# A change to a kernel

A Trainium2 kernel in raw Bass. Each change is traced through the code before it is run; then its result is given, and at the end why.

## The inputs

From the reference program:

~~~python
D_MODEL = 1024
BATCH = 1
SEQ = 256
DEPTH = 2
N_MIXERS = 2
N_MOBA = (DEPTH + 1) // 2
N_GDN = DEPTH // 2
MOBA_HEAD_DIM = 128
MOBA_HEADS = D_MODEL // MOBA_HEAD_DIM
MOBA_WIDTH = MOBA_HEADS * MOBA_HEAD_DIM
MOBA_BLOCK = 256
MOBA_TOP_K = 3
MOBA_Q_CHUNK = 64
MOBA_IN = 4 * MOBA_WIDTH
GDN_HEAD_DIM = 128
GDN_HEADS = D_MODEL // GDN_HEAD_DIM
GDN_WIDTH = GDN_HEADS * GDN_HEAD_DIM
GDN_CONV = 4
GDN_CHUNK = 64
GDN_IN = 4 * GDN_WIDTH + 2 * GDN_HEADS
DEEPNORM_ALPHA = (2.0 * DEPTH) ** 0.25
DEEPNORM_BETA = (8.0 * DEPTH) ** -0.25
LN_EPS = 1e-5
RMS_EPS = 1e-6
L2_EPS = 1e-6
ADA_INIT_SCALE = 0.1
NEG = -1e30
DEPTH_2 = 1
F32 = jnp.float32
EPS = 1e-6
MEM_LEN = 256
GRID_W = 64
CONV_W = 3
ML_HEADS = 4
ML_HEAD_DIM = 128
ML_WIDTH = ML_HEADS * ML_HEAD_DIM
ML_CHUNK = 64
NA_HEADS = 8
NA_HEAD_DIM = 64
NA_WIDTH = NA_HEADS * NA_HEAD_DIM
NA_WIN_ROWS_MAX = 8
NA_WIN_COLS = 16
XA_HEADS = 4
XA_HEAD_DIM = 128
XA_WIDTH = XA_HEADS * XA_HEAD_DIM
N_BRANCHES = 3
D_FF = 2816
def setup_inputs(seed=0):
    out = dict(first_inputs(seed))
    for name, value in second_inputs(seed + 1).items():
        if name != "x":
            out[name + "_2"] = value
    return out
def setup_inputs(seed=0):
    import zlib
    import numpy as np
    out = dict(_drawn_inputs(seed))
    spreads = {}
    factors = {'ln_g': 3.083,
     'gdn_norm_w': 25.836,
     'b_ml_igate_2': 64.0,
     'b_ml_conv_2': 21.582,
     'ml_norm_g_2': 19.131,
     'na_rpb_2': 28.637,
     'mem_norm_g_2': 8.0,
     'b_merge_gate_2': 8.0,
     'b_ffn_conv_2': 20.674,
     'ln_b': 4.091,
     'ffn_norm_g_2': 5.72}
    for name, (base, spread) in spreads.items():
        noise = np.random.default_rng([zlib.crc32(name.encode()), seed]).standard_normal(out[name].shape)
        drawn = base * np.exp(spread * noise) if base else spread * noise
        out[name] = __import__('jax').numpy.asarray(drawn.astype(out[name].dtype))
    for name, factor in factors.items():
        out[name] = (out[name] * factor).astype(out[name].dtype)
    return out
~~~

## The kernel

This version passes the check below. Parts that the changes do not touch are left out, as marked.

~~~python
from contextlib import ExitStack
import numpy as np
import concourse.bass as bass
from concourse import mybir
F32 = mybir.dt.float32
F32R = mybir.dt.float32r
ALU = mybir.AluOpType
ACT = mybir.ActivationFunctionType
X = mybir.AxisListType.X
P = 128
D = 1024
KT = D // P
S = 256
NEG = -1e30
DEPTH = 2
ALPHA = (2.0 * DEPTH) ** 0.25
LN_EPS = 1e-5
EPS = 1e-6
FF = 2816
# ... lines 20 to 26 stand in the diff
RAW = 4
ADA = 48
STAGES = [("moba_in", 32), ("moba_out", 8), ("gdn_in", 32), ("gdn_out", 8),
          ("mem_kv", 8), ("w_in", 32), ("merge", 24), ("branch", 12), ("w_out", 8), ("ffn_up", 44),
          ("ffn_down", FT)]
FIRST = {}
_n = 0
for _name, _count in STAGES:
    FIRST[_name] = _n
# ... lines 36 to 42 stand in the diff
LOADED["moba_in"] = MIXED - 2 * 12
STRIDE = {n: 8 if n == "moba_in" else 4 for n in FIRST}
STEP = {n: 2 if n == "moba_in" else 1 for n in FIRST}
COUNT = dict(STAGES)
def place(name, n):
    if name == "moba_in" and n < ROWS:
        return n
    if name == "moba_in" and n < 12:
        return OPENED[n - ROWS]
    if name == "moba_in" and n >= 28:
        return PLAIN + n - 28
    return LOADED[name] + STRIDE[name] * (n // GROUP) + STEP[name] * (n % GROUP)
PARAMS = [("c", 8), ("ada_b", 48), ("ln_g", 16), ("ln_b", 16), ("gdn_conv", 96), ("gdn_norm", 1),
          ("ml_conv", 24), ("ml_conv_b", 8), ("ml_norm", 4), ("mix_norm", 8), ("mem_norm", 8),
          ("merge_b", 24), ("ffn_norm", 8), ("ffn_conv", 66), ("ffn_conv_b", 22),
          ("a_log", 1), ("dt_bias", 1), ("b_ig", 1), ("b_fg", 1)]
PCOL = {}
_n = 0
for _name, _count in PARAMS:
    PCOL[_name] = _n
# ... lines 63 to 69 stand in the diff
    CCOL[_name] = _n
    _n += _count
NCONST = _n
ML_ROWS = 36
PAIRS = [("na", h) for h in range(0, 8, 2)] + [("xa", h) for h in range(0, 4, 2)]
def build(nc, io):
    ctx = ExitStack()
    with ctx:
        _program(nc, io, ctx)
def _program(nc, io, ctx):
    def sb(name, shape, dt=F32):
        return ctx.enter_context(nc.sbuf_tensor(name, shape, dt))
# ... lines 82 to 109 left out
    def sem(name):
        name = shared.get(name, name)
        if name not in sems:
            sems[name] = ctx.enter_context(nc.semaphore(name))
        return sems[name]
    def after(name, n):
        return sem(name), n + start.get(name, 0)
# ... lines 117 to 123 left out
    SPARE = (FT - KT) * S
    core_a = nc.alloc_sbuf_tensor_at("core_a", [P, SPARE], F32, offset=in_hi_end - 4 * SPARE)
    core_b = nc.alloc_sbuf_tensor_at("core_b", [P, SPARE], F32, offset=in_lo_end - 4 * SPARE)
# ... lines 127 to 139 left out
    cs_wide = sb("cs_wide", [P, KT, 32])[:]
# ... lines 141 to 146 left out
    ps = ctx.enter_context(nc.psum_tensor("ps", [P, 8, 512], F32))
    def area(at, *shape, of=work):
        v = of[:, at:at + int(np.prod(shape))]
        return v.rearrange("p (a b) -> p a b", a=shape[0]) if len(shape) == 2 else v
# ... lines 151 to 154 left out
    gdn_wg = area(0, KT, 40, of=late_tiles)
    ml_wg = area(320, KT, 64 + ML_ROWS, of=late_tiles)
    sq_of = {"ln0": proj[:, 24:32, :], "mem": sq, "ln1": sq, "mix": sq, "ffn": sq}
    h_t = area(2048, KT, S)
    vnat = [area(3072, 512, of=part) for part in (core_a, core_b)]
# ... lines 160 to 163 left out
    bias = [area(2048 + 512 * n, 2, S, of=part) for part in (core_a, core_b) for n in range(2)]
# ... lines 165 to 170 left out
    gsq = area(4096, 4, S)
    kv_flat = memkv[:].rearrange("p a b -> p (a b)")
    vnat_flat = mem_vnat[:].rearrange("p a b -> p (a b)")
    moba_vnat = area(0, 2, D, of=kv_flat)
    lg["moba"] = [area(512 * n, 2, S, of=vnat_flat) for n in range(2)]
    pt["moba"] = area(4096, 2, S)
    gated = [area(4608, S), area(4864, S)]
    HEADS, MATS, C = 8, 16, 64
    lt, aqk = area(0, MATS, P), area(2048, MATS, P)
    dec = [area(2048 + 512 * g, 4, P) for g in range(4)]
    kdg = area(0, MATS, P, of=kv_flat)
    qg = area(0, HEADS, P, of=vnat_flat)
# ... lines 183 to 188 stand in the diff
    tt_full = proj[:, 16:24, :].rearrange("p a (m c) -> p (a m) c", c=P)
    ct = area(0, MATS, C, of=core_b)
    pm = area(2048, MATS, C, of=core_a)
    u0, wn = ([area(1024 * n + 512 * p, 4, P) for p in range(2)] for n in range(2))
    s1, v1 = ([area(1024 * n + 512 * p, 4, P, of=core_b) for p in range(2)] for n in range(2))
    osq = [area(2048, 4, S, of=core_b), area(4096, 4, S)]
    ffn_size = area(3072, S)
    flat_proj = proj[:].rearrange("p a b -> p (a b)")
    ada_in = [area(2048 * n, PAIR * D, of=part) for n, part in
# ... lines 198 to 203 stand in the diff
    ident = consts[:, CCOL["ident"]:CCOL["ident"] + P]
    ones = consts[:, CCOL["one"]:CCOL["one"] + P]
    def pick(t, n):
        a = CCOL["pick"] + 15 - t
        return consts[:, a:a + n]
    def param(name, k=0, n=1, rows_=P):
        return params[0:rows_, PCOL[name] + k:PCOL[name] + k + n]
    def parity(n):
        return consts[:, CCOL["parity"] + n:CCOL["parity"] + n + 1]
    def strip(name, qt):
        a = CCOL[name] + P * (1 - qt)
        return consts[:, a:a + S]
    def half(bank, k):
        return ps[:, bank, k * S:(k + 1) * S]
    def flat(t):
        return t.rearrange("p a b -> p (a b)")
# ... lines 220 to 223 left out
    loaded, hi_done, lo_done, unit_done, taken = (sem(n) for n in
# ... lines 225 to 229 left out
    def _(sp):
        sp.dma_start(params[:], io["params"]).then_inc(sem("params_in"), 16)
        def load(g, src, i=None):
# ... lines 233 to 236 left out
            if i is not None or g >= 2:
                sp.wait_ge(sem(f"slot_in{(g - 2) % RAW}"), at * 16 + 16 * ((g - 2) // RAW + 1))
                sp.sem_inc(loaded, 1)
# ... lines 240 to 252 left out
        def landed(g):
            sp.wait_ge(sem(f"slot_in{g % RAW}"), 16 * (g // RAW + 1))
            sp.sem_inc(loaded, 1)
# ... lines 256 to 299 left out
        for g in (125, 126):
            sp.wait_ge(sem(f"slot_in{g % RAW}"), 16 * (g // RAW + 1))
            sp.sem_inc(loaded, 1)
# ... lines 303 to 308 left out
    def _(pe):
        def unit(u, tag=None, base=0, bank=None):
# ... lines 311 to 316 left out
            mm.then_inc(unit_done, 1)
# ... lines 318 to 342 left out
        def low_tiles(tag, base=0):
            for u in range(GROUP):
# ... lines 345 to 349 left out
                mm.then_inc(unit_done, 1)
# ... lines 351 to 388 left out
        def value_tile(k, bank, base=0):
            cols = slice((k % 2) * 512, (k % 2 + 1) * 512)
# ... lines 391 to 394 left out
            if k % 2:
                mm.then_inc(unit_done, 1)
# ... lines 397 to 403 left out
        def moba_attention(beside):
# ... lines 405 to 415 left out
            for h in range(8):
# ... lines 417 to 428 left out
                pe.wait_ge(taken, all_taken("moba_in", 28 + 4 * (h // 4)))
# ... lines 430 to 437 left out
        def pair_attention(pairs, beside):
# ... lines 439 to 455 left out
            def turned(i, e):
# ... lines 457 to 494 left out
            turned(0, 0)
            beside(2)
            turned(0, 1)
            beside(3)
            both_products(0)
            for i in range(1, len(pairs)):
# ... lines 501 to 503 left out
                turned(i, 0)
                beside(4 * i + 1)
                turned(i, 1)
# ... lines 507 to 516 left out
        def ada_products(p):
# ... lines 518 to 520 left out
            for k in range(KT):
                q = 32 * (k % 4)
                mm = pe.matmul(ps[q:q + 32, 4 + p % 2, 0:S], cs_wide[:, k, :], ada_in[p][:, k * S:(k + 1) * S],
# ... lines 524 to 533 left out
        def first_out(u):
            return half(u % GROUP, u // GROUP)
        def start_row(k, units):
            pe.wait_ge(lo_done, place("moba_in", k) + 1)
            pe.wait_ge(*after("in0_hi", k + 1))
            slot = k % GROUP
            for u in units:
                pe.matmul(first_out(u), w_hi[:, slot, u * P:(u + 1) * P], in_hi[:, k, :],
                          start=(k == 0 and u < GROUP), stop=False)
                pe.matmul(first_out(u), w_lo[:, slot, u * P:(u + 1) * P], in_hi[:, k, :], start=False, stop=False)
            pe.wait_ge(*after("in0_lo", k + 1))
            for u in units:
# ... lines 546 to 556 stand in the diff
        for k in range(KT - 1):
            ada_products(k + 1)
# ... lines 559 to 567 stand in the diff
            unit(n % GROUP)
        project("moba_in", None, first_group=3, groups=3)
        def moba_values(n):
            b, j = divmod(n, GROUP)
            pe.wait_ge(lo_done, place("moba_in", 24 + n) + 1)
            if j == 0:
                pe.wait_ge(taken, all_taken("moba_in", 22 + 2 * b))
            value_piece(j, 2 * b)
        moba_values(0)
        pe.wait_ge(*after("consts_in", 16))
        pe.wait_ge(lo_done, MIXED)
        add_partitions(range(0, 1), "mod_gate")
# ... lines 580 to 583 left out
        opened = {7: (0, 1), 9: (2,), 12: (3,)}
# ... lines 585 to 597 left out
        def beside_moba(n):
            for k in value_tiles.get(n, ()):
                if k == 0:
                    pe.wait_ge(taken, all_taken("moba_in", 24))
                if k % 2 == 0:
                    pe.wait_ge(lo_done, place("moba_in", 28 + k // 2) + 1)
                value_tile(k, 2)
            for u in opened.get(n, ()):
                pe.wait_ge(lo_done, place("moba_out", u) + 1)
                pe.wait_ge(taken, all_taken("moba_in", 28 if u < 2 else 32))
# ... lines 608 to 615 left out
        for u in range(GROUP):
# ... lines 617 to 619 left out
            low_part(u, 7).then_inc(unit_done, 1)
        pe.wait_ge(*after("moba_out", 8))
        project_short("moba_out", None, base=8, first=4)
        def sum_total(out, tag, rest, name, summed=KT - 1, before_last=None):
            pe.wait_ge(*after(f"{tag}_total", summed - 1))
            pe.matmul(out, ones, stat[:, 0, :], start=True, stop=False)
            for k in range(summed, KT):
                if k == KT - 1 and before_last:
                    before_last()
                src, ready = rest(k)
# ... lines 630 to 635 left out
        def late_products(p):
            pe.wait_ge(sem("late_in"), 16 * 4)
            for k in range(KT):
                q = 32 * (k % 4)
                mm = pe.matmul(ps[q:q + 32, (6, 4)[p // 2], (p % 2) * S:(p % 2 + 1) * S], cs_wide[:, k, :],
# ... lines 641 to 669 left out
        def z_unit(n):
# ... lines 671 to 677 left out
            mm.then_inc(unit_done, 1)
# ... lines 679 to 700 left out
        def spread_decay():
            pe.wait_ge(*after("gdn_spread_rows", 4))
            for m in range(2):
                for g in range(4):
                    own = slice(32 * g, 32 * g + 8)
# ... lines 706 to 744 left out
        for b in range(4):
            r = slice(32 * b, 32 * b + 32)
# ... lines 747 to 753 left out
        z_unit(28)
        natural_k_again(2)
        natural_k_again(3)
        z_unit(29)
        gram_q(0)
        gram_q(1)
        def quarter(q):
            return slice(32 * q, 32 * q + 32)
        def low_half(b):
            return slice(C * b, C * b + 32)
        def high_half(b):
            return slice(C * b + 32, C * b + 64)
# ... lines 766 to 772 stand in the diff
                    mm = pe.matmul(ps[b, 4 + s, n * C:(n + 1) * C], tt[b, m, :], ident[b, b], start=True, stop=True)
            mm.then_inc(sem("gdn_tp"), 1)
        pe.wait_ge(*after("gdn_aqk", 1))
        z_unit(30)
        pe.wait_ge(*after("gdn_ct", 4))
        pe.wait_ge(taken, all_taken("gdn_in", 30))
        for s in range(2):
            pe.wait_ge(*after("gdn_t", s + 1))
            for m, n in mats(s):
                for b in (slice(0, C), slice(C, P)):
                    mm = pe.matmul(ps[b, s, n * C:(n + 1) * C], ct[b, m, :], tc[b, m, :], start=True, stop=True)
            mm.then_inc(sem("gdn_p"), 1)
        gram_q(2)
        for s in range(2):
            pe.wait_ge(*after("gdn_ps", s + 1))
            for m, n in mats(s):
                for b in (slice(0, C), slice(C, P)):
                    mm = pe.matmul(ps[b, 2 + 2 * s, n * C:(n + 1) * C], tt[b, m, :], pm[b, m, :], start=True, stop=True)
            mm.then_inc(sem("gdn_d"), 1)
            for m, n in mats(s):
                for b in (slice(0, C), slice(C, P)):
                    mm = pe.matmul(ps[b, 3 + 2 * s, n * C:(n + 1) * C], pm[b, m, :], tt[b, m, :], start=True, stop=True)
# ... lines 795 to 829 left out
        def heads(s):
            return [(q, slice(q * P, (q + 1) * P), 8 * s + 2 * q, 8 * s + 2 * q + 1) for q in range(4)]
        pe.wait_ge(taken, all_taken("gdn_in"))
        pe.wait_ge(*after("gdn_aqk", 4))
        pe.wait_ge(*after("gdn_vb", MATS))
# ... lines 835 to 880 left out
        def spread_roots(s):
            pe.wait_ge(*after("gdn_weighted", 2 * s + 2))
            pe.wait_ge(*after("gdn_rms", s + 1))
            for q in range(4):
                row = slice(32 * q, 32 * q + 1)
# ... lines 886 to 915 left out
        memory_pass(2).then_inc(unit_done, 1)
# ... lines 917 to 962 left out
        def unit_from(n):
# ... lines 964 to 969 left out
            mm.then_inc(unit_done, 1)
# ... lines 971 to 1019 left out
        for i in range(3):
# ... lines 1021 to 1024 left out
            for u in range(GROUP):
# ... lines 1026 to 1030 left out
                mm.then_inc(unit_done, 1)
# ... lines 1032 to 1056 left out
        def down(k, t):
            u = k % GROUP
            for c in range(2):
                cols = slice(c * 512, (c + 1) * 512)
# ... lines 1061 to 1067 left out
        for k in range(FT - GROUP):
            open_down(k)
            down(k, 0)
            down(k, 1).then_inc(unit_done, 1)
# ... lines 1072 to 1078 left out
    def _(act):
        act_in = [0]
        def link(ins):
            act_in[0] += 1
            ins.then_inc(sem("act_chain"), 1)
            act.wait_ge(*after("act_chain", act_in[0]))
        def high_part(r, u, i=None, stride=0):
            c = slice((r % PAIR) * UNIT * P, (r % PAIR + 1) * UNIT * P)
# ... lines 1087 to 1094 left out
        def high(name, n):
            if FIRST[name] + n >= GROUP:
                act.wait_ge(unit_done, FIRST[name] + n - GROUP + 1)
            high_part(place(name, n), n % GROUP)
        def project(name, evac, first_group=0, groups=None):
            first = FIRST[name]
            groups = COUNT[name] // GROUP if groups is None else groups
            with act.Fori(first_group, first_group + groups) as i:
                for u in range(GROUP):
                    act.wait_ge(unit_done, i * GROUP + (first + u + 1))
# ... lines 1105 to 1131 left out
        act.sem_inc(taken, GROUP)
        act.wait_ge(*after("params_in", 16))
        act.activation(cs[:], param("c", 0, 8), ACT.Silu).then_inc(sem("cs_ready"), 1)
        act.wait_ge(*after("cs_ready", 1))
        def copy_rows(k):
            act.wait_ge(sem("ada_rows"), k + 1)
            if k >= 2:
                act.wait_ge(sem("ada_columns"), k - 1)
            act.copy(ada_rows[k % 2], half(4 + k % 2, 0)).then_inc(sem("ada_copied"), 1)
        def first_input(k):
            act.wait_ge(*after("h0", k + 1))
            act.copy(in_hi[:, k, :], first_h[:, k, :]).then_inc(sem("in0_hi"), 1)
            act.activation(x_t[:, k, :], x_t[:, k, :], ACT.Copy, scale=ALPHA).then_inc(sem("x_alpha"), 1)
        copy_rows(0)
        act.wait_ge(sem("first_row_in"), 16)
# ... lines 1147 to 1153 stand in the diff
                high("moba_in", n)
            first_input(k + 1)
# ... lines 1156 to 1168 stand in the diff
            act.copy(dst, half(n % GROUP if bank is None else bank, 0)).then_inc(taken, 1)
        def stream(name, n, dst):
            copy_out(name, n, dst)
            high(name, n + GROUP)
        def values_out(bank, dst):
            act.copy(dst[0], ps[:, bank, :]).then_inc(taken, 1)
            act.copy(dst[1], ps[:, bank + 1, :]).then_inc(taken, 3)
        def moba_attention(finish, beside, round_next):
            for h in range(9):
                if h < 8:
                    act.wait_ge(*after("moba_max", h + 1))
                    for qt in range(2):
# ... lines 1181 to 1188 left out
                if h < 8:
# ... lines 1190 to 1193 left out
                    act.copy(flat(pt["moba"])[:, 0:3 * P], ps[:, 6, 0:3 * P]).then_inc(sem("moba_pt"), 1)
                    round_next(2 * h)
        def pair_attention(pairs, finish, gate, round_next):
# ... lines 1197 to 1203 left out
            def turned_out(i, e):
# ... lines 1205 to 1209 left out
                act.copy(flat(pair_pt[e]), ps[:, 6, :]).then_inc(sem(f"{name}_pt"), 1)
# ... lines 1211 to 1245 left out
        act.wait_ge(taken, all_taken("moba_in", 24))
        act.activation(proj[:, 16:24, :], proj[:, 16:24, :], ACT.Silu).then_inc(sem("moba_z"), 1)
        root_table()
        def natural_v(b):
            act.wait_ge(unit_done, FIRST["moba_in"] + 28 + 4 * b)
            values_out(2 * b, [moba_vnat[:, t, b * 512:(b + 1) * 512] for t in range(2)])
        def beside_moba(n):
            if n in (1, 3, 5):
                high("moba_out", n // 2)
# ... lines 1255 to 1261 left out
        def after_pt(n):
            if n == 8:
                high("moba_out", 3)
        for n in range(28, 32):
            high("moba_in", n)
# ... lines 1267 to 1271 left out
        for n in range(KT):
            high("moba_out", n + GROUP)
# ... lines 1274 to 1304 left out
        for n in range(16, 24):
            act.wait_ge(unit_done, FIRST["gdn_in"] + n + 1)
            evac_conv(n // GROUP, n % GROUP)
            high("gdn_in", n + GROUP)
# ... lines 1309 to 1327 left out
        def z_out(n):
            act.wait_ge(unit_done, FIRST["gdn_in"] + n + 1)
            act.copy(proj[:, n, :], half(n % 2 if n < 30 else 6, 0)).then_inc(taken, 1)
            if n < 28:
                high("gdn_in", n + GROUP)
# ... lines 1333 to 1336 left out
        def decay(g):
            act.wait_ge(*after("gdn_diff", g + 1))
            act.activation(flat(dec[g]), flat(dec[g]), ACT.Exp).then_inc(sem("gdn_dec"), 1)
# ... lines 1340 to 1367 left out
        act.wait_ge(*after("gdn_zero", 1))
        act.wait_ge(*after("gdn_lt", 4))
        for b in range(4):
            c = slice(32 * (b % 2) + 16, 32 * (b % 2) + 32)
            r = slice(32 * b, 32 * b + 32)
            act.activation(ct[r, :, c], lt[r, :, 32 * b + 16:32 * b + 32], ACT.Copy, scale=parity(2)[r, :]
# ... lines 1374 to 1383 left out
        def low_half(b):
            return slice(C * b, C * b + 32)
        def high_half(b):
            return slice(C * b + 32, C * b + 64)
        def mats(s):
            return slice(8 * s, 8 * s + 8)
        def blocks(bank, n=C):
            return ps[:, bank, 0:8 * n].rearrange("p (m c) -> p m c", c=n)
        for s in range(2):
            act.wait_ge(*after("gdn_tp", s + 1))
            act.copy(tc[:, mats(s), :], blocks(4 + s)).then_inc(sem("gdn_t"), 1)
        z_out(30)
# ... lines 1396 to 1402 stand in the diff
        high("gdn_out", 1)
        z_out(31)
        for s in range(2):
            act.wait_ge(*after("gdn_p", 2 + s + 1))
            for b in range(2):
                ins = act.copy(pm[high_half(b), mats(s), 0:32], blocks(s, 32)[high_half(b), :, :])
            ins.then_inc(sem("gdn_ps"), 1)
        for s in range(2):
            act.wait_ge(*after("gdn_d", 2 + s + 1))
            act.mul(tc[high_half(0), mats(s), 0:32], blocks(2 + 2 * s, 32)[high_half(0), :, :], -1.0
                    ).then_inc(sem("gdn_t"), 1)
# ... lines 1414 to 1416 left out
        high("gdn_out", 2)
        for s in range(2):
# ... lines 1419 to 1423 left out
            act.mul(flat(wn[s]), ps[:, (7, 1)[s], :], -1.0).then_inc(sem("gdn_ws"), 1)
        high("gdn_out", 3)
        act.activation(proj[:, 24:32, :], proj[:, 24:32, :], ACT.Silu).then_inc(sem("gdn_silu"), 1)
        root_table()
        def output_squares(s, q):
            act.wait_ge(*after("gdn_ot", 2 * s + q + 1))
            act.activation(flat(osq[s][:, 2 * q:2 * q + 2, :]), ps[:, 2 + 2 * s + q, :], ACT.Square
# ... lines 1431 to 1450 left out
        for n in range(KT):
            high("gdn_out", n + GROUP)
# ... lines 1453 to 1459 left out
        def key_out(n):
            act.wait_ge(unit_done, FIRST["mem_kv"] + n + 1)
            act.copy(memkv[:, n, :], half(n, 0)).then_inc(taken, 1)
            high("mem_kv", n + GROUP)
# ... lines 1464 to 1466 left out
        for k in range(KT + 1):
# ... lines 1468 to 1471 left out
            if k >= 1:
                act.wait_ge(*after("ln1_x", k))
                if k == 7:
                    act.wait_ge(unit_done, FIRST["mem_kv"] + 5)
# ... lines 1476 to 1479 left out
        for n in range(4, 8):
            for k in (2 * n - 8, 2 * n - 7):
                square("mix", x_t, k)
            act.wait_ge(unit_done, FIRST["mem_kv"] + n + 1)
            high("mem_kv", n + GROUP)
        values_out(0, [mem_vnat[:, t, :] for t in range(2)])
        high("w_in", 4)
        high("w_in", 5)
# ... lines 1488 to 1491 left out
        high("w_in", 6)
        high("w_in", 7)
# ... lines 1494 to 1497 left out
        for n in range(GROUP, 2 * GROUP):
            copy_out("w_in", n, proj[:, n, :], last_bank(n))
            high("w_in", n + GROUP)
# ... lines 1501 to 1504 left out
        for n in range(8, 16):
            if n < 12:
                act.wait_ge(unit_done, FIRST["w_in"] + n + 1)
                high("w_in", n + GROUP)
# ... lines 1509 to 1525 left out
        def ml_exp(h):
            act.wait_ge(*after("ml_diff", h + 1))
            act.activation(flat(eb[h % 2]), flat(eb[h % 2]), ACT.Exp).then_inc(sem("ml_exp"), 1)
        def ml_stream(n):
            if 24 <= n < 28:
                act.wait_ge(unit_done, FIRST["w_in"] + n + 1)
                high("w_in", n + GROUP)
                if n == 27:
                    values_out(0, vnat)
            else:
                copy_out("w_in", n, proj[:, n, :], last_bank(n))
                if n != 30:
                    high("w_in", n + GROUP)
        ml_exp(0)
        for h in range(4):
# ... lines 1541 to 1547 left out
            act.copy(flat(pt["ml"]), ps[:, 7, :]).then_inc(sem("ml_pt"), 1)
            if h < 3:
                ml_stream(22 + 3 * h)
            else:
                high("w_in", 30 + GROUP)
# ... lines 1553 to 1556 left out
        inverse_root(flat(gsq), flat(ps[:, 6:8, :]), eps_col(EPS), 1.0 / P, "ml_root")
# ... lines 1558 to 1563 left out
        def gate(n):
            act.wait_ge(unit_done, FIRST["merge"] + n + 1)
# ... lines 1566 to 1580 left out
        pair_attention(PAIRS, finish, gate, lambda n: high("merge", n + GROUP))
# ... lines 1582 to 1589 left out
        for n in range(COUNT["branch"]):
            high("branch", n + GROUP)
# ... lines 1592 to 1595 left out
        for n in range(KT):
            high("w_out", n + GROUP)
# ... lines 1598 to 1605 left out
        def ffn(i, base):
            first = FIRST["ffn_up"] + GROUP * base
            for m in range(2):
                for u in (2 * m, 2 * m + 1):
                    act.wait_ge(unit_done, i * GROUP + (first + u + 1))
# ... lines 1611 to 1627 left out
        act.wait_ge(unit_done, FIRST["ffn_down"])
# ... lines 1629 to 1632 left out
        for n in range(FT - GROUP):
            high("ffn_down", n + GROUP)
# ... lines 1635 to 1651 left out
    def _(dve):
        count = [0]
        def link(ins):
            count[0] += 1
            ins.then_inc(sem("dve_chain"), 1)
            dve.wait_ge(*after("dve_chain", count[0]))
        def unit_at(r, i=None, stride=0):
            c = slice((r % PAIR) * UNIT * P, (r % PAIR + 1) * UNIT * P)
# ... lines 1660 to 1670 left out
            low_part(unit_at(LOADED[name] + STRIDE[name] + STEP[name] * u, i, STRIDE[name]), u)
        def project(name, before=None, first_group=0, groups=None):
            groups = COUNT[name] // GROUP if groups is None else groups
            with dve.Fori(first_group, first_group + groups) as i:
                for u in range(GROUP):
                    if before:
                        before(i, u)
                    low_in_loop(name, i, u)
        def split(tag, tiles, src, base=0):
            for k in range(tiles):
                dve.wait_ge(*after(f"{tag}_hi", k + 1))
                dve.tensor_tensor(in_lo[:, base + k, :], src(k), in_hi[:, base + k, :].bitcast(F32), ALU.subtract
# ... lines 1683 to 1688 stand in the diff
        link(dve.memset(cs_wide, 0.0))
        dve.sem_inc(sem("conv_free"), GROUP)
        dve.wait_ge(*after("params_in", 16))
        scale_b = param("ada_b", KT, KT)
        link(dve.tensor_scalar(scale_b, scale_b, 1.0, None, ALU.add))
        dve.wait_ge(*after("cs_ready", 1))
        dve.tensor_copy(cs_wide[:, :, 0:1], cs[:].rearrange("p (a b) -> p a b", b=1)).then_inc(sem("cs_wide"), 1)
        dve.memset(rows[:], 0.0)
        flat_mod = mod[:].rearrange("p a b -> p (a b)")
        def modulation(at, chunks, column, one_plus=None):
            link(dve.tensor_tensor(flat_mod[:, KT * at:KT * (at + chunks)], ps[:, 7, column:column + KT * chunks],
                                   param("ada_b", KT * at, KT * chunks), ALU.add))
# ... lines 1701 to 1707 left out
        for k in range(KT):
# ... lines 1709 to 1714 left out
            dve.tensor_scalar(first_h[:, k, :], x_t[:, k, :], mod[:, 0, 8 + k:9 + k], mod[:, 0, k:k + 1], ALU.mult, ALU.add
                              ).then_inc(sem("h0"), 1)
            for n in lows_ahead.get(k, ()):
                low("moba_in", n)
            dve.wait_ge(*after("in0_hi", k + 1))
            dve.tensor_tensor(in_lo[:, k, :], first_h[:, k, :], in_hi[:, k, :].bitcast(F32), ALU.subtract
                              ).then_inc(sem("in0_lo"), 1)
            for n in lows_behind.get(k, ()):
                low("moba_in", n)
        dve.wait_ge(*after("acc_zero", 1))
        def rest(k, r):
            dve.wait_ge(loaded, r // PAIR + 1)
# ... lines 1727 to 1740 stand in the diff
                dve.wait_ge(hi_done, i * GROUP + (12 + u + 1))
                low_part(unit_at(MIXED + 2 * u, i, 8), u)
                r = MIXED + 2 * u + 1
                dve.wait_ge(loaded, i * (8 // PAIR) + (r // PAIR + 1))
                dve.wait_ge(lo_done, i * 8 + r)
                a = acc[:, bass.ds(i // 2 + 1, 1), :].rearrange("p a b -> p (a b)")
                dve.scalar_tensor_tensor(a, unit_at(r, i, 8), cs[:, bass.ds((i % 2) * GROUP + u, 1)], a,
                                         ALU.mult, ALU.add).then_inc(lo_done, 1)
        def pair_attention(pairs, logits, finish, beside):
            def maximum(i, e):
                name, h = pairs[i]
                dve.wait_ge(*after(f"{name}_scores", h + e + 1))
# ... lines 1753 to 1773 left out
            for t in range(2):
                two = proj[:, 2 * t:2 * t + 2, :]
                dve.tensor_tensor(two, two, gsq[:, 2 * t:2 * t + 2, :], ALU.mult).then_inc(sem("ml_rms"), 1)
# ... lines 1777 to 1812 left out
        dve.sem_inc(sem("mod_read"), 1)
        for n in range(28, 31):
            low("moba_in", n)
# ... lines 1816 to 1820 left out
        def moba_head(h):
# ... lines 1822 to 1849 left out
            if h == 0:
                low("moba_in", 31)
# ... lines 1852 to 1856 left out
        def residual(name, n, gate=None, unit=None):
            y = half(n % GROUP, 0)
            dve.wait_ge(unit_done, FIRST[name] + (n if unit is None else unit) + 1)
# ... lines 1860 to 1883 left out
        modulation(3, 2, KT, one_plus=4)
# ... lines 1885 to 1926 left out
        def low_half(b):
            return slice(C * b, C * b + 32)
        def high_half(b):
            return slice(C * b + 32, C * b + 64)
        def mats(s):
            return slice(8 * s, 8 * s + 8)
# ... lines 1933 to 1945 left out
            diff(g)
        dve.tensor_tensor(kcol[:, 0, 0:8], gcol[:, 32:40], gcol[:, 0:8], ALU.subtract).then_inc(sem("gdn_kx"), 1)
        dve.tensor_copy(kcol[:, 0, 8:16], gcol[:, 8:16]).then_inc(sem("gdn_kx"), 1)
        dve.wait_ge(*after("gdn_root", 1))
        link(dve.tensor_tensor(kcol[:, 2, :], kcol[:, 2, :], gcol[:, 16:32], ALU.mult))
        for g in range(4):
            dve.wait_ge(*after("gdn_gk", g + 1))
            dve.wait_ge(*after("gdn_dec", g + 1))
            for j in range(4):
                at = (j % 2) * 8 + 2 * g + j // 2
                ins = dve.scalar_tensor_tensor(lt[:, 4 * g + j, :], ps[:, (6, 7, 4, 5)[g], j * P:(j + 1) * P],
# ... lines 1957 to 1963 stand in the diff
        dve.wait_ge(sem("gdn_corner"), 1)
        def square16(v):
            return v[:, 0:256].rearrange("p (i j) -> p i j", i=16)
        def diagonal(v, n, a, b, w):
            return v.rearrange("p (n r) -> p n r", n=n)[:, :, a * 16:b * 16].rearrange(
                "p n (i j) -> p n i j", j=16)[:, :, :, 0:w]
        link(dve.tensor_scalar(square16(corner), gathered[:, :, 0:16], parity(0), None, ALU.mult))
        link(dve.scalar_tensor_tensor(square16(corner), gathered[:, :, 16:32], parity(1), square16(corner), ALU.mult, ALU.add))
        link(dve.tensor_copy(diagonal(inverse, 4, 1, 2, 1), diagonal(corner, 4, 1, 2, 1)))
        for c in (2, 3):
            t = product[:, 0:4 * c * c].rearrange("p (n j i) -> p n j i", n=4, j=c)
# ... lines 1975 to 1989 left out
            for b in range(n):
                x = inverse[:, b * r + 16 * w:b * r + 32 * w].rearrange("p (i j) -> p i j", j=16)[:, :, w:2 * w]
                ins = dve.tensor_tensor(t[:, b], x.rearrange("p c (o i) -> p c o i", o=1).to_broadcast([P, w, w, w]),
                                        m[:, b].rearrange("p (o c) j -> p o j c", o=1).to_broadcast([P, w, w, w]), ALU.mult)
            link(ins)
            for b in range(n):
                x = inverse[:, b * r + 16 * w:b * r + 32 * w].rearrange("p (i j) -> p i j", j=16)[:, :, 0:w]
                ins = dve.tensor_reduce(x, t[:, b], X, ALU.add)
            link(ins)
        merge(4)
        low("gdn_in", 29)
# ... lines 2001 to 2011 stand in the diff
                              ).then_inc(sem("gdn_aqk"), 1)
        low("gdn_in", 30)
        masked_q(0)
        masked_q(1)
        dve.wait_ge(*after("gdn_natv", 4))
        link(dve.memset(tt_full, 0.0))
        low("gdn_in", 31)
        for s in range(2):
            dve.wait_ge(*after("gdn_d", s + 1))
            dve.wait_ge(*after("gdn_t", 2))
            dve.tensor_tensor(tc[:, mats(s), :], tc[:, mats(s), :], blocks(2 + 2 * s), ALU.subtract).then_inc(sem("gdn_t"), 1)
        masked_q(2)
        for s in range(2):
            dve.wait_ge(*after("gdn_dt", s + 1))
            for b in range(4):
                r, c = slice(32 * b, 32 * b + 32), slice(32 * (b % 2), 32 * (b % 2) + 32)
                ins = dve.tensor_tensor(tt_full[r, mats(s), 32 * b:32 * b + 32], tt[r, mats(s), c],
# ... lines 2029 to 2047 left out
        for s in range(2):
            dve.wait_ge(*after("gdn_s1", s + 1))
            dve.tensor_copy(flat(s1[s]), ps[:, 4 + s, :]).then_inc(sem("gdn_s1s"), 1)
# ... lines 2051 to 2063 left out
        def gate_output(t):
            two = proj[:, 2 * t:2 * t + 2, :]
            dve.wait_ge(*after("gdn_weighted", t + 1))
            dve.wait_ge(*after("gdn_gated_bc", t + 1))
            dve.tensor_tensor(two, two, ps[:, 2 * t:2 * t + 2, 0:S], ALU.mult).then_inc(sem("gdn_gated"), 1)
# ... lines 2069 to 2102 left out
        for k in range(KT):
            if k in (2, 5):
                low("mem_kv", 6 + k // 3)
            if k == 6:
                dve.wait_ge(unit_done, FIRST["mem_kv"] + 5)
# ... lines 2108 to 2118 left out
        for u in range(GROUP):
            dve.wait_ge(unit_done, FIRST["w_in"] + u + 1)
# ... lines 2121 to 2156 left out
        dve.sem_inc(sem("ml_cols_taken"), 1)
# ... lines 2158 to 2204 left out
        def logits(name, h):
            out, scores = flat(pair_lg[h % 2]), ps[:, 4 + h % 2, :]
            if name == "na":
                dve.wait_ge(*after("na_bias", h + 1))
                ins = dve.scalar_tensor_tensor(out, scores, 64.0 ** -0.5, flat(bias[h % 4]), ALU.mult, ALU.add)
# ... lines 2210 to 2219 left out
        for n in range(COUNT["branch"]):
            b, u = divmod(n, GROUP)
            dve.wait_ge(unit_done, first + n + 1)
# ... lines 2223 to 2235 left out
            else:
                dve.sem_inc(sem("merged"), 1)
# ... lines 2238 to 2250 left out
        dve.sem_inc(sem("ffn_pair_free"), 2)
        def ffn(i, base, weights_first=False):
# ... lines 2253 to 2256 left out
            for m in range(2):
                dve.wait_ge(unit_done, i * GROUP + (first + 2 * m + 1))
# ... lines 2259 to 2315 left out
    def _(pool):
# ... lines 2317 to 2326 left out
                ins.then_inc(sem(f"{tag}_total"), 1)
        pool.wait_ge(sem("gate_w_hi"), 2)
        for w, hi, lo in ((gdn_wg, gdn_wg_hi, gdn_wg_lo), (ml_wg, ml_wg_hi, ml_wg_lo)):
            pool.tensor_tensor(lo[:], w, hi[:].bitcast(F32), ALU.subtract).then_inc(sem("gate_w_lo"), 1)
        pool.wait_ge(*after("moba_scores", 8))
        for p in (1, 2):
            pool.dma_start(late_in[p], io["ada_late"][p]).then_inc(sem("late_in"), 16)
        pool.wait_ge(*after("moba_pv", 8))
        pool.dma_start(late_in[0], io["ada_late"][0]).then_inc(sem("late_in"), 16)
        pool.wait_ge(*after("moba_out", 8))
        pool.dma_start(late_in[3], io["ada_late"][3]).then_inc(sem("late_in"), 16)
        pool.wait_ge(*after("consts_in", 16))
# ... lines 2339 to 2347 stand in the diff
            pool.wait_ge(*after("gdn_qe", g + 1))
            two = qg[:, 2 * g:2 * g + 2, :]
            pool.tensor_tensor(two, two, proj[:, 2 * g:2 * g + 2, P:S], ALU.mult).then_inc(sem("gdn_qg"), 1)
        pool.wait_ge(*after("gdn_gq", 4))
        pool.dma_start(proj[:, 8:16, :], io["mem_t"]).then_inc(sem("mem_in"), 16)
        total("mem", sq, lambda k: after("mem_sq", k + 1))
        pool.wait_ge(*after("mem_sumsq", 1))
        total("ln1", x_t, lambda k: (taken, all_taken("gdn_out", k + 1)), KT - 3)
        pool.wait_ge(*after("ln1_sum", 1))
        total("mix", sq, lambda k: after("mix_sq", k + 1))
        pool.wait_ge(unit_done, FIRST["mem_kv"] + 8)
        mask = consts[:, CCOL["colmask"]:CCOL["colmask"] + S].rearrange("p (a b) -> p a b", a=1).to_broadcast([P, 2, S])
# ... lines 2360 to 2363 left out
                pool.dma_start(bias[e % 4], io["na_bias"][e]).then_inc(sem(f"na_bias_in{e % 4}"), 16)
            for e in (h, h + 1):
                pool.wait_ge(*after(f"na_bias_in{e % 4}", 16 * (e // 4 + 1)))
                if e == 0:
                    pool.wait_ge(*after("in5_lo", KT))
                pool.tensor_tensor(bias[e % 4], bias[e % 4], mask, ALU.add).then_inc(sem("na_bias"), 1)
        total("ffn", sq, lambda k: after("ffn_sq", k + 1))
        pool.wait_ge(*after("ffn_root", 2))
        pool.wait_ge(*after("in8_lo", KT))
        for k in range(KT):
            pool.wait_ge(taken, all_taken("ffn_up", 8 + k))
            pool.tensor_tensor(x_t[:, k, :], x_t[:, k, :], ffn_size, ALU.mult).then_inc(sem("x_seed"), 1)
# ... lines 2376 to 2381 stand in the diff
        "one": one,
        "back": np.hstack([NEG * one, np.where(j >= i, 0.0, NEG), zero]),
# ... lines 2384 to 2390 stand in the diff
    ok = (c[None, :] >= start[:, None]) & (c[None, :] < start[:, None] + w)
    out["colmask"] = np.tile(np.where(ok, 0.0, NEG), (2, 4))
    return np.ascontiguousarray(np.hstack([out[n] for n, _ in CONSTS]).astype(np.float32))
def _pairs(blocks):
    u = blocks.shape[0]
    return np.ascontiguousarray(blocks.reshape(u // PAIR, PAIR * UNIT, P, P).transpose(0, 2, 1, 3)
                                .reshape(u // PAIR, P, PAIR * UNIT * P))
def _rows_of(blocks):
    return blocks.transpose(0, 2, 1, 3).reshape(-1, P, UNIT * P)
def _paired(units):
    return np.ascontiguousarray(units.reshape(-1, PAIR, P, UNIT * P).transpose(0, 2, 1, 3).reshape(-1, P, PAIR * UNIT * P))
# ... lines 2402 to 2416 left out
def kernel(**inputs):
    import concourse.bacc as bacc
    from concourse.bass_utils import run_bass_kernel_spmd
    t = {k: np.asarray(v) for k, v in inputs.items()}
    a = {}
    w_in = t["w_in_2"][0]
    gdn = t["gdn_w_in"][0]
    moba = t["moba_w_in"][0]
    moba_in = np.concatenate([_rows_of(_by_output(np.concatenate([moba[:, :2048], moba[:, 3072:]], 1))),
                              _by_token(moba[:, 2048:3072])])
    moba_out = _rows_of(_by_output(t["moba_w_out"][0]))
    ada = t["ada_w"].reshape(2, KT, P, 3, KT, P)
    a["ada_first"] = np.ascontiguousarray(ada[0, :, :, 0:2].transpose(3, 1, 0, 2, 4).reshape(KT, P, PAIR * D))
# ... lines 2430 to 2437 stand in the diff
                                         .reshape(4, P, PAIR * D))
    a["moba_out"] = _paired(moba_out)
    a["gdn_in"] = _pairs(_by_output(gdn[:, :4096]))
    a["gdn_out"] = _pairs(_by_output(t["gdn_w_out"][0]))
    w = t["w_mem_kv_2"][0]
    a["mem_kv"] = _paired(np.concatenate([_rows_of(_by_output(w[:, :512])), _by_token(w[:, 512:])]))
    by_output = lambda *at: _rows_of(_by_output(np.concatenate([w_in[:, b:e] for b, e in at], 1)))
    a["w_in"] = _paired(np.concatenate([by_output((0, 1024)), _by_token(w_in[:, 1024:1536]),
                                        by_output((1536, 2048), (2064, 3088)), _by_token(w_in[:, 3088:3600]),
                                        by_output((3600, 4112))]))
    a["merge"] = _pairs(_by_output(w_in[:, 4112:]))
# ... lines 2449 to 2453 left out
    a["ffn_up"] = _pairs(np.stack([up[:FT], up[FT:]], 1).reshape(2 * FT, KT, P, P))
# ... lines 2455 to 2467 left out
    q = np.arange(S)
# ... lines 2469 to 2490 left out
~~~

## The check

Each version is built for the chip and then run in the instruction-level simulator with its race detector on. The run must end, and the outputs must be finite and agree with the reference within bounds. A version can fail by a data race, a semaphore race, a deadlock, NaN or inf, wrong values, a read of memory that it has not written, or a refusal by the build. The simulator fills memory that was never written with NaN and refuses most reads of bytes that still belong to an earlier tile.

## Change 1, to the kernel above

~~~diff
--- before.py
+++ after.py
@@ -20,7 +20,7 @@
 FT = FF // P
 UNIT = 8
 FFN_IN = FT - KT
-WARM = 2
+WARM = 7
 MEM_IN = FT - KT
 GROUP = 4
 PAIR = 2
@@ -36,7 +36,7 @@
     _n += _count
 UNITS = _n
 ROWS = 8
-OPENED = (8, 10, 14, 16)
+OPENED = (8, 9, 12, 13)
 MIXED = 20
 PLAIN = MIXED + 2 * 16
 LOADED = {n: f + 24 for n, f in FIRST.items()}
@@ -63,7 +63,7 @@
     _n += _count
 NPARAM = _n
 CONSTS = [("ident", P), ("one", P), ("neg", 3 * P), ("back", 3 * P), ("upper", P), ("colmask", S),
-          ("pick", 31), ("parity", 4)]
+          ("pick", 31), ("parity", 6)]
 CCOL = {}
 _n = 0
 for _name, _count in CONSTS:
@@ -183,6 +183,7 @@
     vb = area(0, MATS, P, of=core_a)
     qsq = [area(2048, 4, S, of=core_b), area(0, 4, S, of=core_b)]
     gathered, product = area(2048, MATS, 32, of=core_b), area(2560, 512, of=core_b)
+    turned = area(2560, MATS, 32, of=core_b)
     corner, inverse = area(3072, 272, of=core_b), area(3072, 272, of=core_a)
     middle = area(3344, 64, of=core_a)
     tc, tt = area(4096, MATS, C), area(1024, MATS, C, of=core_b)
@@ -198,6 +199,7 @@
               ((0, work), (1, work), (0, kv_flat), (0, core_a), (0, core_b), (0, flat_proj), (1, flat_proj), (2, flat_proj))]
     late_in = [area(0, PAIR * D, of=kv_flat)] + [area(PAIR * D * n, PAIR * D, of=flat_proj) for n in range(3)]
     late_rows = vnat_flat
+    idle = area(0, S, of=vnat_flat)
     gain = area(4096, D)
     dump = area(0, D)
     y_nat = proj[:, 0:KT, :].rearrange("p (t a) b -> p t (a b)", t=2)
@@ -546,11 +548,14 @@
                 mm = pe.matmul(first_out(u), w_hi[:, slot, u * P:(u + 1) * P], in_lo[:, k, :],
                                start=False, stop=(k == KT - 1 and u >= GROUP))
             return mm
-        pe.wait_ge(sem("cs_wide"), 1)
         def warm(n):
             for _ in range(n):
-                pe.matmul(ps[0:32, 7, S:2 * S], cs_wide[:, 0, :], flat(cs_wide), start=True, stop=True)
+                pe.matmul(ps[0:32, 7, S:2 * S], idle[:, 0:32], idle, start=True, stop=True)
+        pe.wait_ge(sem("dve_chain"), 1)
+        warm(5)
+        pe.wait_ge(sem("cs_wide"), 1)
         ada_products(0)
+        warm(2)
         ada_columns(0)
         warm(WARM)
         bank_pairs = [(u, u + GROUP) for u in range(GROUP)]
@@ -559,9 +564,9 @@
             start_row(k, bank_pairs[0])
             ada_columns(k + 1)
             start_row(k, [u for two in bank_pairs[1:] for u in two]).then_inc(unit_done, 1)
-        for two in bank_pairs:
+        for two in bank_pairs[:-1]:
             start_row(KT - 1, two).then_inc(sem("first_banks"), 1)
-        pe.sem_inc(unit_done, 1)
+        start_row(KT - 1, bank_pairs[-1]).then_inc(unit_done, 1)
         for n in range(ROWS, 12):
             pe.wait_ge(lo_done, place("moba_in", n) + 1)
             pe.wait_ge(taken, GROUP + 2 * (n - ROWS + 1))
@@ -766,7 +771,7 @@
         def mats(s):
             return [(m, m - 8 * s) for m in range(8 * s, 8 * s + 8)]
         pe.wait_ge(*after("gdn_kdg", MATS))
-        pe.wait_ge(*after("gdn_scattered", 4))
+        pe.wait_ge(*after("gdn_scattered", 2))
         for s in range(2):
             for m, n in mats(s):
                 for b in (slice(0, C), slice(C, P)):
@@ -1147,7 +1152,7 @@
         act.copy(w_hi[:, 0, :], raw[:, 0, 0:UNIT * P]).then_inc(hi_done, 1)
         first_input(0)
         highs_ahead = {0: (1,), 3: (4,)}
-        highs_behind = {1: (2, 3), 3: (5,), 5: (6, 7), 6: (8,)}
+        highs_behind = {1: (2, 3), 3: (5,), 5: (6, 7), 6: (8, 9, 10)}
         for k in range(KT - 1):
             copy_rows(k + 1)
             for n in highs_ahead.get(k, ()):
@@ -1156,13 +1161,13 @@
             for n in highs_behind.get(k, ()):
                 high("moba_in", n)
         for u in range(GROUP):
-            act.wait_ge(sem("first_banks"), u + 1)
+            if u < GROUP - 1:
+                act.wait_ge(sem("first_banks"), u + 1)
+            else:
+                act.wait_ge(unit_done, ROWS)
             for n in (u, u + GROUP):
                 act.copy(proj[:, n, :], half(u, n // GROUP)).then_inc(taken, 1)
-            if u == 1:
-                high("moba_in", 9)
-        for n in (10, 11):
-            high("moba_in", n)
+        high("moba_in", 11)
         project("moba_in", plain(proj), first_group=2, groups=4)
         def copy_out(name, n, dst, bank=None):
             act.wait_ge(unit_done, FIRST[name] + n + 1)
@@ -1396,7 +1401,7 @@
         for s in range(2):
             act.wait_ge(*after("gdn_p", s + 1))
             act.copy(pm[:, mats(s), :], blocks(s)).then_inc(sem("gdn_ps"), 1)
-        act.wait_ge(*after("gdn_scattered", 4))
+        act.wait_ge(*after("gdn_scattered", 2))
         for n in range(2):
             act.activation(qsq[n], proj[:, 4 * n:4 * n + 4, :], ACT.Square).then_inc(sem("gdn_qsq"), 1)
         high("gdn_out", 0)
@@ -1683,6 +1688,7 @@
                                   ).then_inc(sem(f"{tag}_lo"), 1)
         def h_tile(k):
             return h_t[:, k, :]
+        link(dve.memset(idle, 0.0))
         link(dve.memset(small[:, 1, 14:15], EPS))
         link(dve.memset(small[:, 1, 15:16], LN_EPS))
         link(dve.memset(small[:, 1, 12:13], 1.0))
@@ -1727,14 +1733,12 @@
             dve.wait_ge(lo_done, r)
             dve.scalar_tensor_tensor(acc[:, 0, :], unit_at(r), cs[:, k:k + 1], acc[:, 0, :], ALU.mult, ALU.add
                                      ).then_inc(lo_done, 1)
-        rest(0, 9)
         low("moba_in", 9)
-        for k, r in ((1, 11), (2, 12), (3, 13)):
+        for k, r in ((0, 10), (1, 11)):
             rest(k, r)
         low("moba_in", 10)
-        rest(4, 15)
         low("moba_in", 11)
-        for k, r in ((5, 17), (6, 18), (7, 19)):
+        for k, r in ((2, 14), (3, 15), (4, 16), (5, 17), (6, 18), (7, 19)):
             rest(k, r)
         with dve.Fori(0, 4) as i:
             for u in range(GROUP):
@@ -1957,7 +1961,7 @@
                                                kcol[:, 2, at:at + 1], dec[g][:, j, :], ALU.mult, ALU.mult)
             ins.then_inc(sem("gdn_lt"), 1)
         low("gdn_in", 28)
-        dve.wait_ge(*after("gdn_zero", 4))
+        dve.wait_ge(*after("gdn_zero", 3))
         dve.wait_ge(*after("gdn_packed", 1))
         dve.transpose(gathered[:].rearrange("p c (h m) -> p c h m", h=2),
                       ps[:, 2, :].rearrange("p (m h c) -> p c h m", m=16, h=2)).then_inc(sem("gdn_corner"), 1)
@@ -2001,11 +2005,11 @@
         merge(8)
         dve.tensor_scalar(gathered[:, :, 0:16], square16(inverse), parity(2), None, ALU.mult)
         link(dve.tensor_scalar(gathered[:, :, 16:32], square16(inverse), parity(3), None, ALU.mult))
-        dve.wait_ge(*after("gdn_zero", 2))
-        for b in range(4):
-            r = slice(32 * b, 32 * b + 32)
-            dve.transpose(tt[r, :, 32 * (b % 2):32 * (b % 2) + 32].rearrange("p m (h c) -> p c h m", h=2),
-                          gathered[r].rearrange("p c (h m) -> p c h m", h=2)).then_inc(sem("gdn_scattered"), 1)
+        link(dve.transpose(turned.rearrange("p m (h c) -> p c h m", h=2),
+                           gathered[:].rearrange("p c (h m) -> p c h m", h=2)))
+        for c in range(2):
+            dve.tensor_scalar(tt[:, :, 32 * c:32 * c + 32], turned, parity(4 + c), None, ALU.mult
+                              ).then_inc(sem("gdn_scattered"), 1)
         def masked_q(g):
             dve.wait_ge(*after("gdn_gq", g + 1))
             dve.tensor_tensor(flat(aqk[:, 4 * g:4 * g + 4, :]), ps[:, (6, 7, 7, 7)[g], :], flat(dec[g]), ALU.mult
@@ -2339,9 +2343,8 @@
         total("ln0", x_t, lambda k: (taken, all_taken("moba_out", k + 1)))
         pool.wait_ge(taken, all_taken("moba_out"))
         pool.memset(ct, 0.0).then_inc(sem("gdn_zero"), 1)
-        pool.memset(tt, 0.0).then_inc(sem("gdn_zero"), 1)
         pool.memset(inverse, 0.0).then_inc(sem("gdn_zero"), 1)
-        pool.wait_ge(*after("gdn_zero", 3))
+        pool.wait_ge(*after("gdn_zero", 2))
         pool.memset(inverse.rearrange("p (d s) -> p d s", s=17)[:, :, 0:1], 1.0).then_inc(sem("gdn_zero"), 1)
         for g in range(4):
             pool.wait_ge(*after("gdn_silu", 2 + g // 2 + 1))
@@ -2376,6 +2379,7 @@
 def _constants():
     i, j = np.meshgrid(np.arange(P), np.arange(P), indexing="ij")
     one, zero = np.ones((P, P)), np.zeros((P, P))
+    upper_half = np.where(np.arange(P) % 64 < 32, 1.0, 0.0)
     even = np.where(np.arange(P) % 32 < 16, 1.0, 0.0)
     out = {
         "ident": np.eye(P),
@@ -2384,7 +2388,7 @@
         "neg": np.hstack([zero, np.where(j <= i, 0.0, NEG), NEG * one]),
         "pick": np.tile(np.arange(31) == 15, (P, 1)),
         "upper": np.where(j >= i, 0.0, NEG),
-        "parity": np.stack([-even, even - 1.0, even, 1.0 - even], 1),
+        "parity": np.stack([-even, even - 1.0, even, 1.0 - even, upper_half, 1.0 - upper_half], 1),
     }
     c, w = np.arange(64), 16
     start = np.clip(c - w // 2, 0, 64 - w)
@@ -2430,8 +2434,7 @@
     rest = np.concatenate([ada[b, :, :, c].reshape(KT, P, D) for b, c in ((0, 2), (1, 0), (1, 1))])
     first = _by_output(moba[:, :ROWS * P])
     a["moba_first"] = _paired(np.ascontiguousarray(first.transpose(1, 2, 0, 3)).reshape(KT, P, ROWS * P))
-    opened = [moba_in[8], rest[0], moba_in[9], rest[1], rest[2], rest[3],
-              moba_in[10], rest[4], moba_in[11], rest[5], rest[6], rest[7]]
+    opened = [moba_in[8], moba_in[9], rest[0], rest[1], moba_in[10], moba_in[11], *rest[2:8]]
     a["mixed"] = _paired(np.concatenate([np.stack(opened), np.stack([moba_in[12:28], rest[8:]], 1).reshape(32, P, D)]))
     a["moba_last"] = _paired(moba_in[28:])
     a["ada_late"] = np.ascontiguousarray(ada[1, :, :, 2].reshape(KT, P, 4, PAIR, P).transpose(2, 1, 0, 3, 4)
~~~

### Trace

1. Hunks in order.
- `WARM` goes 2→7 (PE matmuls into bank 7). `OPENED` becomes (8, 9, 12, 13).
- `parity` goes 4→6 columns.
- `turned` is core_b floats 2560..3072. `idle` is mem_vnat floats 0..256.
- PE warms read `idle`: 5 before the `cs_wide` wait, 2 before `ada_columns(0)`, then 7.
- The 8th `unit_done` rides on the last `start_row`; `first_banks` gives 3.
- `gdn_scattered` waits go 4→2 on PE and ACT.
- ACT highs 9 and 10 move ahead of the evacuation; 11 follows it.
- DVE gains the `idle` memset, the rest/low order changes, and the `gdn_zero` wait goes 4→3.
- The four per-quadrant transposes become one transpose plus two masked multiplies.
- Pool drops the `tt` memset.
- Host: `parity` data and the `opened` row order.

2. Who writes `idle` before PE reads it? `link(dve.memset(idle, 0.0))` stands directly before the former first link of the setup, and no DVE op is printed earlier. It makes `dve_chain` 1, and PE waits for 1. Later chain increments come only after `link` has waited for the first, so the value 1 can only come from this memset. The shape is legal: 128 rows, 32 stationary columns, 256 moving columns, fp32 into one bank.

3. Does anything overwrite `idle` during the warms? The printed users of `vnat_flat` are `lg["moba"]`, `qg` and `late_rows`, all after moba projection work that PE issues after the warms. The printed `ada_in` list does not use it. The placement of `ada_rows` is not printed.

4. Do the warms damage bank 7? They write partitions 0:32, columns 256:512, with start=True. By the Trainium skill's PSUM page this clears bits, not data, over that bank and quadrant. The first five and the next two precede `ada_columns(0)`, so no column result exists yet. After it, the same kind of warm already ran twice; now it runs seven times. Column results are data already written. The flags inside `ada_columns` are not printed, but cleared bits make either flag overwrite in quadrant 0, and the other quadrants are untouched. The `ada_products` sums sit in banks 4 and 5.

5. Row order. `opened` fills rows 8..19: moba 8, moba 9, rest 0, rest 1, moba 10, moba 11, rest 2..7. `place` gives 8, 9, 12, 13. DVE runs low 9 (row 9, `lo_done` 10), rest(0,10), rest(1,11), low 10 (row 12), low 11 (row 13), then rest at 14..19. Each `dve.wait_ge(lo_done, r)` meets exactly r, ending at 20 = `MIXED`. PE waits for 9, 10, 13, 14. The cs column k matches `rest[k]` in every pair.

6. Can the earlier highs deadlock? High 8 waits for `unit_done` 5, high 9 for 6, high 10 for 7. The seventh increment comes from `start_row(6)`, whose inputs are `first_input(6)` and `copy_rows(7)` (needed by `ada_columns(7)`), both earlier on ACT, plus DVE low 6 fed by the high from k=5. `first_input(7)` also precedes them, so DVE can finish its k=7 trip.

7. The raw buffer for high 10: row 12 is group 6, so `loaded` must reach 7. In `load(g)` the mark for g-2 follows the work for g, so group 6 may be marked only by load(8), which reuses the slot of group 4 (rows 8, 9). That would need `lo_done` 10, from low 9, which needs high 9 and the freed slot 1 (`unit_done` 6). High 9 is issued before high 10, and low 9 now precedes every rest. The cycle would have closed had rest 0 stayed in row 9 behind an ACT event, but nothing printed makes it so. The SP waits and the producer of `acc_zero` are left out.

8. Slot reuse: high 10 overwrites slot 2, last used by row 6, after `unit_done` 7. High 11 overwrites slot 3 after 8. DVE's low read of each slot precedes PE's use, hence is covered too.

9. The eighth `unit_done`: increments 1..7 come from k=0..6 and the 8th from the matmul of pair (3, 7) at k=7. ACT's u=0,1,2 wait for `first_banks` 1..3 and u=3 waits for `unit_done` 8 = `ROWS`. The next increment, `unit(0)` for n=8, follows on PE, so the value is unambiguous. `taken` runs 4→6→8→10→12, matching PE's waits. Putting the increment on the matmul is also the completion signal that the skill's PSUM page asks for.

10. `turned` space: `SPARE` is 14·256 = 3584 floats, so 3072 fits. It overlays `product`, whose last reader is the linked reduce in `merge(8)`. `gathered` (2048..2560) and `corner` (3072 on) are disjoint. The first masked write to `gathered` has no link, but the second, later on the strict FIFO, does and is waited for. The old transposes read both writes the same way.

11. Values: the transpose works in 32×32 blocks, so running it on 128 partitions repeats the four quadrant forms. Input blocks are (h, m) at fixed c, and the output strides inside a block are h 16, m 32 rather than m 64. `parity(4)` is 1 where p%64<32, giving quadrants 0 and 2 columns 0:32; `parity(5)` gives quadrants 1 and 3 columns 32:64. This equals `32 * (b % 2)`. The remainder is finite times 0, replacing the memset. Both multiplies together write every byte of `tt`.

12. Waits removed with the `tt` memset: DVE's `gdn_zero` 2. DVE already waited for `gdn_zero` 3, which follows Pool's wait on `all_taken("moba_out")`, so older users of core_b stay ordered. Pool now counts ct 1, inverse 2, diagonal 3, and ACT's wait for 1 still means ct.

13. ACT writes `qsq[0]` over 2048..3072, which now includes `turned`. `after("gdn_scattered", 2)` needs both multiplies complete, closing that overlap. PE's same wait covers both halves of `tt`.

14. Could a shared semaphore keep an old base (4 for `gdn_scattered`, `gdn_zero` or `first_banks`)? `shared` and `start` are not printed, so this stays open and carries no verdict.

15. Constants: `CONSTS` says 6 and the stack has 6 columns, with `parity` last, so no other column moves. The tile grows by 8 bytes per partition.

16. Weighing: no printed line leads to a fault. The riskiest new accesses are `turned` under `qsq`, closed by `gdn_scattered` 2, and the early high 10, closed by low 9 preceding every rest. The remaining doubt is the unseen semaphore bases and the bytes near `idle`. A pass is forecast.

Verdict before the run: it passes the check (chance of passing: 82 in 100).

### Result

The version passed the check.

## Why change 1 passed

A near version failed with a semaphore race:

~~~text
SemaphoreRace: PE (I-1051) increments semaphore 103:unit_multiplied from 7 to 8 and is not ordered after Activation (I-6360)'s wait for it >= 7, which can be met by PE (I-1014) (incremented it to 7) and also by this update: on hardware the wait may pass after either.
~~~

From that version to this one:

~~~diff
--- before.py
+++ after.py
@@ -565,7 +565,7 @@
             ada_columns(k + 1)
             start_row(k, [u for two in bank_pairs[1:] for u in two]).then_inc(unit_done, 1)
-        for two in bank_pairs:
+        for two in bank_pairs[:-1]:
             start_row(KT - 1, two).then_inc(sem("first_banks"), 1)
-        pe.sem_inc(unit_done, 1)
+        start_row(KT - 1, bank_pairs[-1]).then_inc(unit_done, 1)
         for n in range(ROWS, 12):
             pe.wait_ge(lo_done, place("moba_in", n) + 1)
@@ -1162,5 +1162,8 @@
                 high("moba_in", n)
         for u in range(GROUP):
-            act.wait_ge(sem("first_banks"), u + 1)
+            if u < GROUP - 1:
+                act.wait_ge(sem("first_banks"), u + 1)
+            else:
+                act.wait_ge(unit_done, ROWS)
             for n in (u, u + GROUP):
                 act.copy(proj[:, n, :], half(u, n // GROUP)).then_inc(taken, 1)
~~~

The delicate place is `highs_behind = {..., 6: (8, 9, 10)}`. `high("moba_in", 10)` waits for `unit_done` 10 - 4 + 1 = 7 before ACT has waited on any `first_banks`.

In the near version the eighth increment was the standalone `pe.sem_inc(unit_done, 1)`. The message names it: PE's step from 7 to 8 is not ordered after Activation's wait for >= 7, which that update can also meet. The Trainium skill's PSUM page gives the mechanism: a sequencer-only increment may fire while earlier matmuls are in flight. The count could then reach 7 from six matmul increments plus this one. ACT could overwrite slot 2 of `w_hi` while row 6 is still being used.

Here `start_row(KT - 1, bank_pairs[-1]).then_inc(unit_done, 1)` ties the step to a matmul's completion. The TensorE page says matmuls complete in program order, so k=6's increment always comes first. ACT's last pair reads under `act.wait_ge(unit_done, ROWS)`, since `first_banks` now gives 3.

Before the change, the same `sem_inc` was protected because highs 10 and 11 stood after ACT's wait for `first_banks` 4. By then a k=7 matmul, and so k=6's, had completed. High 9 followed `first_banks` 2.

On a chip. No chip run of this version is shown, and a pass in the simulator leaves that open.

The trace in hindsight. The forecast was right. Step 9 decides the case: it counts the increments (seven from k=0..6, the eighth from pair (3, 7)) and says that the one on the matmul is "the completion signal". It did not ask whether the eighth could meet ACT's wait for 7, although step 6 had derived that wait. It tested only the increment after the eighth. Step 16 ranked `turned` and the raw buffer for high 10 as riskiest, not this semaphore, so the main risk was closed only in part. The pass settles, for the simulator, the doubts of step 14 on semaphore bases and of step 3 on bytes near `idle`. Step 7 rested on left-out SP lines and partly on a guess about when group 6 is marked.

To carry over. When a wait on a counting semaphore is moved earlier than the wait that used to cover it, check whether a later standalone `sem_inc` on the producing engine could fill its count. An increment attached to the last matmul cannot overtake an earlier matmul's.
